# A change to a kernel

A Trainium2 kernel in raw Bass. Each change is traced through the code before it is run; then its result is given, and at the end why.

## The inputs

From the reference program:

~~~python
D_MODEL = 1024
BATCH = 1
SEQ = 256
DEPTH = 2
MLA_HEADS = 8
MLA_NOPE = 64
MLA_ROPE = 32
MLA_V = 64
Q_LORA = 384
KV_LORA = 256
ROPE_BASE = 10000.0
DSA_HEADS = 8
DSA_DIM = 64
IDX_HEADS = 8
IDX_DIM = 32
TOPK_MAX = 256
D_MIX = MLA_HEADS * MLA_V + DSA_HEADS * DSA_DIM
N_EXPERTS = 16
N_GROUPS = 4
EXPERTS_PER_GROUP = N_EXPERTS // N_GROUPS
TOP_K_EXPERTS = 2
GROUP_SCORE_K = 2
D_FF_EXPERT = 512
ALPHA = (2.0 * DEPTH) ** 0.25
BETA = (8.0 * DEPTH) ** -0.25
Q_BLOCK = 128
LN_EPS = 1e-5
RMS_EPS = 1e-6
SPLIT_SIZES = (Q_LORA, KV_LORA, MLA_ROPE, DSA_HEADS * DSA_DIM, DSA_DIM, DSA_DIM,
               IDX_HEADS * IDX_DIM, IDX_DIM, IDX_HEADS)
SPLIT_POINTS = tuple(int(v) for v in np.cumsum(SPLIT_SIZES)[:-1])
IN_COLS = int(sum(SPLIT_SIZES))
DSA_V_START = int(sum(SPLIT_SIZES[:5]))
CTX_LEN = 256
GRID_W = 64
N_EVEN = (DEPTH + 1) // 2
N_ODD = DEPTH // 2
DEEPNORM_ALPHA = (2.0 * DEPTH) ** 0.25
DEEPNORM_BETA = (8.0 * DEPTH) ** -0.25
N_MOD = 9
D_FF = 2816
def setup_inputs(seed=0):
    out = dict(first_inputs(seed))
    for name, value in second_inputs(seed + 1).items():
        if name != "x":
            out[name + "_2"] = value
    return out
def setup_inputs(seed=0):
    import zlib
    import numpy as np
    out = dict(_drawn_inputs(seed))
    spreads = {}
    factors = {'q_norm_g': 8.0,
     'kv_norm_g': 8.0,
     'router_bias': 4.081,
     'ctx_2': 7.544,
     'c_ctx_2': 3.819,
     'ada_b_2': 6.797,
     'gdn_a_log_2': 8.0,
     'gdn_dt_bias_2': 3.738,
     'gdn_out_norm_2': 33.965,
     'cf_dw_bias_2': 8.0,
     'cf_ln_g_2': 34.213,
     'cf_ln_b_2': 32.575,
     'attn_q_norm_2': 24.559,
     'attn_k_norm_2': 29.685}
    for name, (base, spread) in spreads.items():
        noise = np.random.default_rng([zlib.crc32(name.encode()), seed]).standard_normal(out[name].shape)
        drawn = base * np.exp(spread * noise) if base else spread * noise
        out[name] = __import__('jax').numpy.asarray(drawn.astype(out[name].dtype))
    for name, factor in factors.items():
        out[name] = (out[name] * factor).astype(out[name].dtype)
    return out
~~~

## The kernel

This version passes the check below. Parts that the changes do not touch are left out, as marked.

~~~python
from contextlib import ExitStack
import numpy as np
import concourse.bass as bass
from concourse import mybir
F32 = mybir.dt.float32
F32R = mybir.dt.float32r
ALU = mybir.AluOpType
ACT = mybir.ActivationFunctionType
AXX = mybir.AxisListType.X
P = 128
D = 1024
DC = D // P
# ... lines 13 to 26 left out
GH, GD = 4, 128
GCONV, CCONV = 5, 31
CCH = 4
AH, AKV, AD = 8, 2, 128
# ... lines 31 to 38 left out
UNIT = 2048
# ... lines 40 to 52 left out
MOD_GROUP = 4
# ... lines 54 to 78 left out
class Stage:
    def __init__(self, name, base, marks):
        self.name, self.base, self.u0, self.split_units = name, dict(base), None, None
# ... lines 82 to 86 left out
    def unit(self, i):
        return self.u0 + (i if self.split_units is None else self.split_units[i])
    def v(self, eng, name):
        return self.base[eng] + (name if isinstance(name, int) else self.names[eng][name])
    def one(self, eng, name):
        self.seen[eng] += 1
        assert self.names[eng][name] == self.seen[eng], (self.name, eng, name, self.seen[eng])
        return 1
# ... lines 95 to 109 left out
def build(nc, w, out):
    with ExitStack() as ctx:
# ... lines 112 to 145 left out
        HM = sb("HM", [P, DC, N2])
        AREA = 24000
        area = sb("area", [P, AREA])
        ps = ctx.enter_context(nc.psum_tensor("ps", [P, 8, 512], F32))
        pe_done, act_done, dve_done = sem("pe_done"), sem("act_done"), sem("dve_done")
# ... lines 151 to 213 left out
        RT = HM[:, :, T:N2]
        OT1 = HM[:, :, 0:T]
# ... lines 216 to 222 left out
        Zr, AB, Gg, Bb = s.take(4, 512), s.take(4, 16), s.take(4, 8), s.take(4, 8)
# ... lines 224 to 232 left out
        big = [Y[:].rearrange("p a b -> p (a b)"), HM[:].rearrange("p a b -> p (a b)")]
# ... lines 234 to 249 left out
        OT2 = HM[:, :, 0:T]
        now = {"pe": 0, "act": 0, "dve": 0}
        stages, streams, unit_count = {}, [], [0]
        def stage(name, **marks):
            st = Stage(name, now, marks)
            for k in now:
                now[k] += st.total[k]
            stages[name] = st
            return st
        def stream(st, tensor, n, first, step, width=UNIT, split=False):
            if st.u0 is None:
                st.u0 = unit_count[0]
            if not split:
                first += st.base["pe"]
            for c in range(n):
                streams.append((lambda picked, c=c: tensor[c], width, lo_done if split else pe_done, first + c * step))
            unit_count[0] += n
        def out_stage(name, tensor):
            stream(stage(name, pe=DC), tensor, DC // 2, 2, 2)
            count["b"] += DC
        def split_out_stage(name, tensor):
            st = stage(name)
            st.h0, st.x0, st.b0 = count["h"], count["x"], count["b"]
            stream(st, tensor, DC // 2, st.h0 + 2, 2, split=True)
            for c in "hxb":
                count[c] += DC
        def ln_stage(name, logits=False):
            st = stage(name, pe=["parts", "mean", "squares", "var"] + ["logits"] * logits,
                       act=[*[f"sq{k}" for k in range(DC)], "squares", "inverse"] + [f"affine{k}" for k in range(DC * logits)],
# ... lines 279 to 298 left out
        def moe_stage(name, l):
            st = stage(name)
            st.layer, st.u0 = l, unit_count[0]
# ... lines 302 to 310 left out
            order_at[st.u0] = st
            st.split_units = [i for i, u in enumerate(MOE_UNITS) if u[1] < 3]
            st.unit_at = {u: st.u0 + i for i, u in enumerate(MOE_UNITS)}
# ... lines 314 to 321 left out
        def ffn_stage(name, segments, wu, wd, n, modulated=None):
            st = stage(name)
# ... lines 324 to 329 left out
            for m in segments:
                for tensor, n in ((wu[c:c + m], m), (wd[c // 2:(c + m) // 2], m // 2)):
                    stream(st, tensor, n, h + 2, 2, split=True)
# ... lines 333 to 335 left out
        L2_ORDER = [*range(GH, 2 * GH), *range(GH)]
# ... lines 337 to 365 left out
                            both(dve, f"inp{i + 1}")
                        if j == 4:
                            both(pe, f"GC{i + 1}")
                        if j == 5:
                            both(dve, f"dec{i + 1}")
                both(pe, f"V{i}")
                if i < 3:
                    both(pe, f"KK{i + 1}")
                    both(act, f"exp{i + 1}")
                both(act, f"vn{i}")
                both(pe, f"O{i}")
                for d in range(2):
                    act += [f"o{i}.{d}"] * (i % 2 == 0) + [f"eg{i + 1}.{d}"] * (i < 3)
            return dict(pe=pe, act=act, dve=dve)
        sites, site_banks, mod_unit_at, sessions = {}, {}, [], []
        def modulation_site(key, n, banks, first_in=None):
            if first_in:
                sessions.append(first_in)
            q0 = len(mod_unit_at)
            sites[key], site_banks[key] = (q0, n, len(sessions)), banks
            assert n % MOD_GROUP == 0, key
            for q in range(q0, q0 + n):
                mod_unit_at.append(unit_count[0])
                streams.append((lambda picked, q=q: w["ada"][q], UNIT, mod_product, q + 1))
                unit_count[0] += 1
        for l in range(DEPTH):
            n = f"b1.{l}."
            st = stage(n + "in", pe=[f"c{c}" for c in range(14)] + ["rows"], act=[f"c{c}" for c in range(14)] + ["rows"])
            stream(st, w["w_in"][l], 7, 2, 2)
            stream(st, w["w_in_rows"][l], 1, 15, 1, DC * 72)
            stage(n + "rms", pe=["I0", "sums"], act=["sq", "inverse", "R0"])
            modulation_site(n + "rms", 4, (2, 3), n + "rms")
            st = stage(n + "up", pe=[f"c{c}" for c in range(10)] + ["rows"], act=[f"c{c}" for c in range(10)] + ["rows"])
            stream(st, w["w_q_up"][l], 2, 3, 3, 3 * QC * P)
            stream(st, w["w_ukv"][l], 1, 11, 1)
            stage(n + "rope", pe=["I1", "swapped"], act=["R1"])
            modulation_site(n + "rope", 4, (2, 3))
            stage(n + "attend", pe=PE_ORDER1, act=ACT_ORDER1, dve=[x for x in DVE_ORDER1 if x[0] not in "habc"])
            for u, m in MOD_IN_ATTEND.items():
                modulation_site(n + u, m, (6, 7))
            out_stage(n + "out", w["w_o"][l])
            ln_stage(n + "ln1", True)
            modulation_site(n + "ln1", 4, (4, 5))
            st = stage(n + "router", pe=["logits", "turn0", "turn1", "counts", "sides", *[f"got{k}" for k in range(DC)]],
                       act=["exp", "turn0", "turn1", "sides", *[f"got{k}" for k in range(DC)]],
                       dve=["groups", "rest0", "order", "select", "rest1", "gates4", "gates"])
            st.x0 = count["x"]
            count["x"] += DC
            modulation_site(n + "router", 4, (7, 1))
            moe_stage(n + "moe", l)
            ln_stage(n + "ln2")
            modulation_site(n + "ln2", 4, (4, 5), n + "ln2")
        for l in range(DEPTH):
            n = f"b2.{l}."
            ffn_stage(n + "ffn0", FF_SEGS, w["ff_up"][l, 0], w["ff_down"][l, 0], N2, (0, 1))
            ln_stage(n + "ln0")
            if l == 0:
                modulation_site(n + "ln0", 4, (4, 5), n + "ln0")
# ... lines 424 to 436 stand in the diff
                modulation_site(n + "scan", 4, (1, 5), n + "scan")
                stage(n + "merge", pe=["turned"], act=["sq", "inverse"], dve=["sums", "ready"])
                modulation_site(n + "merge", 4, (4, 5))
            else:
                order = [f"q{c}" for c in range(AH)] + [f"k{c}" for c in range(AKV)] + ["v"]
                st = stage(n + "in", pe=order, act=order)
                stream(st, w["attn_in"], 5, 2, 2)
                stream(st, w["attn_v"], 1, 11, 1)
                stage(n + "rms", pe=["sums"] + [f"spread{b}" for b in range(6)], act=[f"sq{b}" for b in range(6)] + ["inverse"],
                      dve=["spread"])
                stage(n + "rope", pe=["swapped"])
                stage(n + "attend", pe=PE_ORDER2, act=ACT_ORDER2, dve=DVE_ORDER2)
            if l == 0:
                split_out_stage(n + "out", w["even_out"])
            else:
                out_stage(n + "out", w["attn_out"])
            ln_stage(n + "ln1")
            if l == 0:
                modulation_site(n + "ln1", 4, (4, 5), n + "ln1")
            ffn_stage(n + "ffn1", FF_SEGS, w["ff_up"][l, 1], w["ff_down"][l, 1], N2 if l < DEPTH - 1 else T, (6, 7))
            ln_stage(n + "ln2")
        assert len(mod_unit_at) == DEPTH * MOD_UNITS, len(mod_unit_at)
        def enter(eng, name):
            st = stages[name]
            if st.base["pe"]:
                eng.wait_ge(pe_done, st.base["pe"])
                eng.wait_ge(act_done, st.base["act"])
                eng.wait_ge(dve_done, st.base["dve"])
            return st
        def fl(ap):
            return ap.rearrange("p h k -> p (h k)")
        def fill_ring(sp):
            picked = None
            for u, (source, width, done, value) in enumerate(streams):
                if u in order_at:
                    n = f"b1.{order_at[u].layer}.router"
                    enter(sp, n)
                    sp.dma_start(SLOTS_, w["slots"]).then_inc(slots_in, 16)
                    sp.wait_ge(dve_done, stages[n].v("dve", "order"))
                    picked = [sp.value_load(group_ids[0:1, 0:1], min_val=0, max_val=GROUPS - 1)]
                if u - FIRST_UNITS in order_at:
                    picked += [sp.value_load(group_ids[0:1, k:k + 1], min_val=0, max_val=GROUPS - 1) for k in range(1, GROUPS)]
                if u >= SLOTS:
                    sp.wait_ge(*streams[u - SLOTS][2:])
                sp.dma_start(ring[:, u % SLOTS, 0:width], source(picked)).then_inc(arrived[u % SLOTS], 16)
        def unit_here(pe, u, i=None):
            value = 16 * (u // SLOTS + 1)
            pe.wait_ge(arrived[u % SLOTS], value if i is None else value + 16 * i)
            return ring[:, u % SLOTS, :]
        def dot(pe, dst, pairs, count=None):
            for n, (a, b) in enumerate(pairs):
                ins = pe.matmul(dst, a, b, start=(n == 0), stop=(n == (count or len(pairs)) - 1))
            return ins
        def three(pe, dst, hi, lo, xh, xl, start, stop):
            pe.matmul(dst, hi, xh, start=start, stop=False, skip_group_check=True)
            pe.matmul(dst, hi, xl, start=False, stop=False, skip_group_check=True)
            return pe.matmul(dst, lo, xh, start=False, stop=stop, skip_group_check=True)
        def split_hi(act, st, j, i):
# ... lines 495 to 501 left out
            act.activation(w_hi[:, j % HALVES, :], ring[:, u % SLOTS, (j % 2) * D:(j % 2 + 1) * D], ACT.Copy)\
# ... lines 503 to 582 left out
        def ffn_act(act, name, l, n, src, xh):
# ... lines 584 to 597 left out
            for k in range(DC if name not in FED else 0):
# ... lines 599 to 604 left out
                act.activation(xh[:, k, 0:n], src[:, k, 0:n], ACT.Copy).then_inc(xhi_done, 1)
# ... lines 606 to 705 left out
        def out_pe(pe, name, src, n):
# ... lines 707 to 709 left out
            for d in range(DC):
                wt = unit_here(pe, st.u0 + d // 2)
                o = (d % 2) * D
                dot(pe, ps[:, d, 0:n], [(wt[:, o + k * P:o + (k + 1) * P], src(k)) for k in range(DC)]).then_inc(pe_done, 1)
# ... lines 714 to 747 left out
        def ln_pe(pe, name, n):
# ... lines 749 to 760 left out
            pe.matmul(ps[:, 2, 0:n], mean_of, row[:, 0, 0:n], start=True, stop=True).then_inc(pe_done, st.one("pe", "mean"))
# ... lines 762 to 764 left out
            for k in range(DC):
                pe.wait_ge(act_done, st.v("act", f"sq{k}"))
# ... lines 767 to 769 left out
            pe.matmul(ps[:, 3, 0:n], mean_of, row[:, 1, 0:n], start=True, stop=True).then_inc(pe_done, st.one("pe", "var"))
# ... lines 771 to 785 left out
        def ln_act(act, link, name, n, g, b, follows=None):
            st = enter(act, name)
            split_first(act, split_hi, follows)
            for k in range(DC):
                act.wait_ge(dve_done, st.v("dve", f"centred{k}"))
                act.activation(SQ[:, k, 0:n], Y[:, k, 0:n], ACT.Square).then_inc(act_done, st.one("act", f"sq{k}"))
            act.wait_ge(pe_done, st.v("pe", "squares"))
            act.activation(row[:, 1, 0:n], ps[:, 1, 0:n], ACT.Copy).then_inc(act_done, st.one("act", "squares"))
            act.wait_ge(pe_done, st.v("pe", "var"))
            power(act, link, row[:, 0, 0:n], row[:, 1, 0:n], ps[:, 3, 0:n], 1.0, col("ln_eps")).then_inc(act_done, st.one("act", "inverse"))
# ... lines 796 to 807 left out
        def ln_dve(dve, link, name, n, follows=None):
# ... lines 809 to 811 left out
            dve.wait_ge(pe_done, st.v("pe", "mean"))
# ... lines 813 to 819 left out
            dve.wait_ge(act_done, st.v("act", "inverse"))
# ... lines 821 to 841 left out
        def folded_act(act, name, n):
            st = stages[name]
            at, feeds = FOLDED[name][0], FOLDED[name][4]
            V_ = VM if feeds else HM
            for k in range(DC):
                act.wait_ge(dve_done, st.v("dve", f"scaled{k}"))
                for part, c in halves_of(n):
                    to = x_hi[:, k, c] if feeds else HM[:, k, c]
                    ins = act.activation(to, V_[:, k, c], ACT.Identity, bias=FOLD[:, at, 1, k, part:part + 1])
                ins.then_inc(xhi_done if feeds else hm_done, 1)
        def folded_dve(dve, name, n):
            st = stages[name]
            at, feeds = FOLDED[name][0], FOLDED[name][4]
            V_ = VM if feeds else HM
# ... lines 856 to 882 left out
        def attend_pe(pe, name, order, scores, mix, block_of, S, PT, RB):
# ... lines 884 to 888 left out
            for step in order:
# ... lines 890 to 916 left out
        def attend_act(act, name, order, heads, S, PT, RB):
            st = enter(act, name)
            flat = ps[:].rearrange("p a b -> p (a b)")
            for step in order:
# ... lines 921 to 929 left out
                elif kind == "P":
                    act.wait_ge(pe_done, st.v("pe", f"T{u}"))
                    ins = act.activation(fl(PT[u % 2]), flat[:, 2048:4096], ACT.Copy)
                else:
                    act.wait_ge(pe_done, st.v("pe", f"B{u}"))
                    ins = act.activation(fl(RB[:, u % 2, :, :]), ps[:, 5, :], ACT.Copy)
# ... lines 936 to 939 left out
        def attend_dve(dve, link, name, order, S, heads, scales, masks, RB, mx, inverse, spread_, outs):
# ... lines 941 to 943 left out
            for step in order:
# ... lines 945 to 947 left out
                elif kind in "ab":
# ... lines 949 to 962 left out
                elif kind == "N":
                    dve.wait_ge(act_done, st.v("act", f"E{u}"))
                    link(dve.reciprocal(inverse, total(u, 0, heads)))
                    out_, in_ = spread_(RB[:, u % 2, :, :], inverse)
# ... lines 967 to 972 left out
        def in1_pe(pe, n):
            st = enter(pe, n)
            for c in range(14):
                wt = unit_here(pe, st.u0 + c // 2)
# ... lines 977 to 979 left out
                dot(pe, ps[:, c % 8, 0:T], [(wt[:, o + k * P:o + (k + 1) * P], X[:, k, 0:T]) for k in range(DC)])\
                    .then_inc(pe_done, st.one("pe", f"c{c}"))
            wt = unit_here(pe, st.u0 + 7)
            pe.wait_ge(act_done, st.v("act", "c7"))
            for t in range(TT):
                ins = dot(pe, ps[:, 6 + t, 0:72], [(X[:, k, t * P:(t + 1) * P], wt[:, k * 72:(k + 1) * 72]) for k in range(DC)])
            ins.then_inc(pe_done, st.one("pe", "rows"))
            pe.drain().then_inc(pe_done, 1)
        def copy_marked(act, st, bank, pairs, mark):
            act.wait_ge(pe_done, st.v("pe", mark))
            for dst, src in pairs:
                ins = act.activation(dst, src, ACT.Copy)
            ins.then_inc(act_done, st.one("act", mark))
        def in1_act(act, n):
# ... lines 994 to 996 left out
            for c, dst in enumerate(plain):
                copy_marked(act, st, c % 8, [(dst, ps[:, c % 8, 0:T])], f"c{c}")
            act.wait_ge(pe_done, st.v("pe", "rows"))
            for t in range(TT):
                act.activation(IW[:, t, :], ps[:, 6 + t, 0:H], ACT.Copy, scale=H ** -0.5)
                ins = act.activation(DV[:, t, :], ps[:, 6 + t, H:H + VD], ACT.Copy)
            ins.then_inc(act_done, st.one("act", "rows"))
            act.drain().then_inc(act_done, 1)
        def rms1_pe(pe, n):
            st = enter(pe, n)
            index_scores(pe, 0).then_inc(pe_done, st.one("pe", "I0"))
            pe.wait_ge(act_done, st.v("act", "sq"))
            dot(pe, ps[:, 0, 0:T], [(mean_of, HM[:, k, 0:T]) for k in range(QC)])
            dot(pe, ps[:, 1, 0:T], [(mean_of, HM[:, QC + k, 0:T]) for k in range(KVC)]).then_inc(pe_done, st.one("pe", "sums"))
            modulation(pe, n, site_banks[n])
            pe.drain().then_inc(pe_done, 1)
        def rms1_act(act, link, n):
            st = enter(act, n)
            act.activation(HM[:, 0:QC, 0:T], QA, ACT.Square)
            act.activation(HM[:, QC:QC + KVC, 0:T], KVA, ACT.Square).then_inc(act_done, st.one("act", "sq"))
            act.wait_ge(pe_done, st.v("pe", "sums"))
            act.activation(row[:, 1, 0:T], ps[:, 0, 0:T], ACT.Ln, scale=float(D) / Q_LORA, bias=col("rms_eps"))
            link(act.activation(row[:, 1, T:N2], ps[:, 1, 0:T], ACT.Ln, scale=float(D) / KV_LORA, bias=col("rms_eps")))
            act.activation(row[:, 0, :], row[:, 1, :], ACT.Exp, scale=-0.5).then_inc(act_done, st.one("act", "inverse"))
# ... lines 1021 to 1023 left out
        def rms1_dve(dve, link, n, l):
            st = enter(dve, n)
            dve.wait_ge(act_done, st.v("act", "inverse"))
# ... lines 1027 to 1031 left out
        def up1_pe(pe, n):
            st = enter(pe, n)
            modulation_kept(pe, n[:-2] + "rms")
            for c in range(6):
                wt = unit_here(pe, st.u0 + c // 3)
                o = (c % 3) * QC * P
                dot(pe, ps[:, c, 0:T], [(wt[:, o + k * P:o + (k + 1) * P], QA[:, k, :]) for k in range(QC)])\
                    .then_inc(pe_done, st.one("pe", f"c{c}"))
            wt = unit_here(pe, st.u0 + 2)
            for c in range(6, 10):
# ... lines 1042 to 1044 left out
                dot(pe, ps[:, c % 8, 0:T], [(wt[:, o + k * P:o + (k + 1) * P], KVA[:, k, :]) for k in range(KVC)])\
                    .then_inc(pe_done, st.one("pe", f"c{c}"))
            pe.wait_ge(act_done, st.v("act", "c3"))
            for t in range(TT):
                ins = dot(pe, ps[:, 2 + t, :], [(KVA[:, k, t * P:(t + 1) * P], wt[:, 1024 + k * 512:1024 + (k + 1) * 512])
# ... lines 1050 to 1052 left out
        def up1_act(act, n):
            st = enter(act, n)
            for c in range(6):
                copy_marked(act, st, c, [(QN[:, c, :] if c < 4 else QR[:, c - 4, :], ps[:, c, 0:T])], f"c{c}")
            for c in range(4):
                copy_marked(act, st, (c + 6) % 8, [(KN[:, c, :], ps[:, (c + 6) % 8, 0:T])], f"c{c + 6}")
            act.wait_ge(pe_done, st.v("pe", "rows"))
            ins = act.activation(V, ps[:, 2:2 + TT, :], ACT.Copy)
# ... lines 1061 to 1075 left out
        def rope1_dve(dve, link, n):
# ... lines 1077 to 1080 left out
            link(dve.tensor_tensor(HM[:, 0:3, 0:T], ps[:, 0:2, :].rearrange("p a (b t) -> p (a b) t", b=2)[:, 0:3, :], outer(con("sin32"), 3), ALU.mult))
            dve.tensor_tensor(QR, QR, HM[:, 0:2, 0:T], ALU.add)
            dve.tensor_tensor(KR, KR, HM[:, 2, 0:T], ALU.add)
# ... lines 1084 to 1104 left out
        def tile(t):
            return slice(t * P, (t + 1) * P)
# ... lines 1107 to 1140 left out
        def spread1(out_, inverse):
            return (out_.rearrange("p b (e d) -> p b e d", e=2),
                    inverse.rearrange("p (e b) -> p b e", e=2).unsqueeze(3).broadcast_to([P, 4, 2, VD]))
        def got_bank(k):
            return k if k < 6 else k - 4
        def router_pe(pe, n):
# ... lines 1147 to 1159 left out
            dot(pe, ps[:, 6, 0:4], [(ones, ing[0]), (ones, ing[1])])
            dot(pe, ps[:, 6, 4:8], [(con("tri0"), ing[0])])
            dot(pe, ps[:, 6, 8:12], [(ones, ing[0]), (con("tri0"), ing[1])]).then_inc(pe_done, st.one("pe", "counts"))
# ... lines 1163 to 1173 left out
            for k in range(DC):
# ... lines 1175 to 1178 left out
                dot(pe, ps[:, got_bank(k), 0:SLOT_N], [(x_[:, t, k * P:(k + 1) * P], S_r[:, t, 0:SLOT_N]) for x_ in (XT_hi, XT_lo) for t in range(TT)])\
                    .then_inc(pe_done, st.one("pe", f"got{k}"))
            pe.drain().then_inc(pe_done, 1)
        def router_act(act, n, follows):
            st = enter(act, n)
            act.activation(row[0:E_N, 0, 0:T], ps[0:E_N, 6, 0:T], ACT.Exp, scale=-1.0).then_inc(act_done, st.one("act", "exp"))
            for k in range(DC):
                act.activation(m_hi[:, k, :], X[:, k, 0:T], ACT.Copy).then_inc(xhi_done, 1)
            for t in range(TT):
                act.wait_ge(pe_done, st.v("pe", f"turn{t}"))
                act.activation(XT_hi[:, t, :].rearrange("p (a b) -> p a b", a=2), ps[:, 2 + 2 * t:4 + 2 * t, :], ACT.Copy)\
                   .then_inc(act_done, st.one("act", f"turn{t}"))
            copy, g = lambda out_, in_: act.activation(out_, in_, ACT.Copy), sites[n][0] // MOD_GROUP
            modulation_rows(act, copy, site_banks[n], g)
            act.wait_ge(pe_done, st.v("pe", "sides"))
            for r, m in enumerate(SIDE_ROWS):
                ins = act.activation(ST_[0:m, r, :], ps[0:m, 7 - r // 2, (r + 1) % 2 * T:((r + 1) % 2 + 1) * T], ACT.Copy)
# ... lines 1196 to 1198 left out
            for k in range(DC):
                act.wait_ge(pe_done, st.v("pe", f"got{k}"))
                act.activation(XG[:, k, :], ps[:, got_bank(k), 0:SLOT_N], ACT.Copy).then_inc(act_done, st.one("act", f"got{k}"))
# ... lines 1202 to 1204 left out
        def router_dve(dve, link, n, l, follows):
# ... lines 1206 to 1244 left out
            sq = lambda i: M4[:, i, :].rearrange("p (a b) -> p a b", a=4)
# ... lines 1246 to 1248 left out
            link(dve.tensor_tensor(sq(1), outer(key, 4), inner(key, 4), ALU.is_gt))
            link(dve.tensor_reduce(place, sq(1), AXX, ALU.add))
            link(dve.tensor_tensor(sq(2), outer(place, 4), inner(con("count4"), 4), ALU.is_equal))
            dve.tensor_tensor(sq(4), sq(2).rearrange("p k g -> p g k"), outer(con("rank_base"), 4), ALU.mult)
            link(dve.tensor_tensor(sq(3), sq(2), outer(con("count4"), 4), ALU.mult))
            link(dve.tensor_reduce(pick_, sq(3), AXX, ALU.add))
            dve.tensor_copy(group_ids[:], pick_).then_inc(dve_done, st.one("dve", "order"))
# ... lines 1256 to 1258 left out
            link(dve.tensor_reduce(base, sq(4), AXX, ALU.add))
# ... lines 1260 to 1289 left out
        def moe_pe(pe, n):
# ... lines 1291 to 1319 left out
            def gates():
# ... lines 1321 to 1326 left out
                for r, (a, m) in enumerate(zip(RANK_AT, SIDE_ROWS)):
                    ins = dot(pe, ps[0:m, 6, 4 * r:4 * r + 4], [(S_[:, t, a:a + m], M4[:, 7, 4 * t:4 * t + 4]) for t in range(TT)])
                ins.then_inc(gates_up, 1)
            def up_third(i):
                if i:
                    pe.wait_ge(third_copied, st.layer * PAIRS + i)
                for hh, kind in enumerate("AB"):
                    wt = unit_here(pe, st.unit_at[kind, 3, i])
                    for q in range(4):
                        k = 4 * hh + q
                        for e in range(2):
                            at = q * N2 + e * T
                            ins = pe.matmul(ps[64 * e:64 * e + 64, 2, 0:T], XG[:, k, SPLIT_SLOTS:SLOT_N], wt[:, at:at + T],
# ... lines 1340 to 1346 left out
            def down_third(i):
                pe.wait_ge(third_copied, st.layer * PAIRS + i + 1)
                wt = unit_here(pe, st.unit_at["D", 3, i])
                for f in range(2):
                    for e in range(2):
                        ins = pe.matmul(ps[64 * e:64 * e + 64, 3, :], HT3[:, i % 2, f, :], wt[:, f * D + e * 512:f * D + (e + 1) * 512],
# ... lines 1353 to 1431 left out
        def moe_act(act, n):
# ... lines 1433 to 1441 left out
            def third_copy(i):
# ... lines 1443 to 1445 left out
                act.activation(HT3[:, i % 2, :, :].rearrange("p a b -> p (a b)"), ps[:, 2, T:T + P], ACT.Copy).then_inc(third_copied, 1)
            for i in range(PAIRS):
# ... lines 1448 to 1456 left out
                if i == 0:
                    act.wait_ge(gates_up, st.layer + 1)
                    act.activation(gate_b[:].rearrange("p (a b) t -> p a (b t)", a=2), ps[:, 4:6, :], ACT.Copy)
                    act.activation(GS, ps[:, 6, 0:12].rearrange("p (a b) -> p a b", b=4), ACT.Copy).then_inc(gates_in, 1)
# ... lines 1461 to 1463 left out
                if i == 0:
                    act.activation(xg_hi[:], XG[:, :, 0:SPLIT_SLOTS], ACT.Copy).then_inc(slots_hi, 1)
# ... lines 1466 to 1469 left out
            act.activation(YR[:, 2, 0:512], ps[:, 3, :], ACT.Copy).then_inc(back_act, 1)
# ... lines 1471 to 1473 left out
            def rows_out(r):
                act.wait_ge(half_used, st.h0 + HALF_AT["D", 1 + r, PAIRS - 1] + 2)
                m = RANK_SLOTS[r]
                act.activation(YR[0:m, r, 0:512], ps[0:m, 2, :], ACT.Copy).then_inc(back_act, 1)
            def copied(i):
                m = RANK_SLOTS[i // PAIRS]
                act.wait_ge(small_turned, st.s0 + i + 1)
                act.activation(e_hi[:, 2 * (i % 2):2 * (i % 2) + 2, 0:m], ps[:, i % 2, 0:T].rearrange("p (a b) -> p a b", a=2)[:, :, 0:m], ACT.Copy)\
# ... lines 1482 to 1579 left out
        def modulation_product(pe, banks, g):
            if g:
                pe.wait_ge(mod_copied, g)
            for r in range(MOD_GROUP):
                wt = unit_here(pe, mod_unit_at[g * MOD_GROUP + r])
                for t in range(4):
                    h, j = divmod(t, 2)
                    ins = pe.matmul(ps[32 * t:32 * t + 32, banks[0], :], cond32[:, 4 * h + r, :], wt[:, t * 512:(t + 1) * 512],
# ... lines 1588 to 1595 left out
            ins.then_inc(mod_turned, 1)
        def modulation_kept(pe, key):
            q0, n, session = sites[key]
            pe.wait_ge(mod_kept, (q0 + n) // MOD_GROUP)
        def modulation_copies(eng, copy, key):
            q0, n, session = sites[key]
            banks = site_banks[key]
            for g in range(q0 // MOD_GROUP, (q0 + n) // MOD_GROUP):
                modulation_rows(eng, copy, banks, g)
                modulation_keep(eng, copy, banks, g)
        def modulation_rows(eng, copy, banks, g):
            eng.wait_ge(mod_product, (g + 1) * MOD_GROUP)
            if g:
                eng.wait_ge(mod_turned, g)
            copy(mod_rows, ps[:, banks[0], :]).then_inc(mod_copied, 1)
        def modulation_keep(eng, copy, banks, g):
            eng.wait_ge(mod_turned, g + 1)
            if g:
                eng.wait_ge(mod_added, g)
            turned = ps[:, banks[1], :].rearrange("p (b h j x) -> p h j b x", b=4, h=2, j=2)
            copy(mod_flat[:, 8 * g:8 * g + 8, :].rearrange("p (j b) e -> p j b e", j=2), turned[:, 0, :, :, 0:2])
            copy(mod_half, turned[:, 1, :, :, 0:2]).then_inc(mod_kept, 1)
        def act_copies(act, key):
            modulation_copies(act, lambda out_, in_: act.activation(out_, in_, ACT.Copy), key)
        def modulation_pool(pool):
            started = 0
            pool.wait_ge(act_step, 1)
            for key, (q0, n, session) in sites.items():
                if session > started:
                    started = session
                    enter(pool, sessions[session - 1])
                    pool.tensor_copy(cond32.rearrange("p k (a b) -> p k a b", b=2), condT[:].unsqueeze(2).broadcast_to([P, DC, 16, 2]))\
                        .then_inc(mod_cond, 1)
                for g in range(q0 // MOD_GROUP, (q0 + n) // MOD_GROUP):
                    pool.wait_ge(mod_kept, g + 1)
                    raw = mod_flat[:, 8 * g:8 * g + 8, :]
                    pool.tensor_tensor(raw, raw, small_part[:].rearrange("p (c e) -> p c e", e=2), ALU.add).then_inc(mod_added, 1)
                    pool.wait_ge(mod_added, g + 1)
                    l, c0 = divmod(8 * g, N_MOD * DC)
                    a = COLS[f"adab{l}"][0] + c0
                    pool.tensor_tensor(raw, raw, inner(cols[:, a:a + 8], 2), ALU.add)
                    if c0 + 8 == N_MOD * DC:
                        pool.drain()
                        for m in (1, 4, 7):
                            pool.tensor_scalar(MD[:, l, m, :, :], MD[:, l, m, :, :], 1.0, None, ALU.add)
                        for m in (2, 8):
                            pool.tensor_scalar(MD[:, l, m, :, :], MD[:, l, m, :, :], 0.5, None, ALU.mult)
                        pool.drain().then_inc(mod_ready, 1)
        def in2_pe(pe, n):
            st = stages[n]
            def chunk(c, k):
                if c == 0:
                    pe.wait_ge(hm_done, k + 1)
                return HM[:, k, :]
            def z_unit(u):
                wt = unit_here(pe, st.u0 + 11 + u)
                for t in range(4):
# ... lines 1653 to 1659 stand in the diff
                    modulation_kept(pe, n[:-2] + "ln0")
                if c >= 8:
                    pe.wait_ge(act_done, st.v("act", f"c{c - 8}"))
# ... lines 1663 to 1673 stand in the diff
            z_unit(0).then_inc(pe_done, st.one("pe", "z0"))
            for c in range(2 * GH):
                pe.wait_ge(act_done, st.v("act", f"sq{c}"))
                i, j = divmod(c, 4)
                ins = pe.matmul(ps[32 * j:32 * j + 32, 7, :], con("pick32", 32 * i, 32), Y[:, c, :], start=i == 0, stop=i == 1,
                                tile_position=(0, 32 * j), skip_group_check=True)
            ins.then_inc(pe_done, st.one("pe", "sums"))
            pe.wait_ge(act_done, st.v("act", "sq"))
            dot(pe, ps[:, 6, :], [(mean_of, VAL[:, c, :]) for c in range(CCH)]).then_inc(pe_done, st.one("pe", "var"))
            z_unit(1).then_inc(pe_done, st.one("pe", "z"))
            pe.wait_ge(act_done, st.v("act", "ab"))
            pe.wait_ge(act_done, st.v("act", "inverse"))
            for at, c in enumerate(L2_ORDER):
                i, j = divmod(c, 4)
                if at >= 4:
                    pe.wait_ge(dve_done, st.v("dve", f"l2.{L2_ORDER[at - 4]}"))
                pe.matmul(ps[:, 4 + at % 4, :], sel_c[32 * j:32 * j + 32, i, :], row[32 * j:32 * j + 32, 0, :], start=True, stop=True,
                          tile_position=(32 * j, 0)).then_inc(pe_done, st.one("pe", f"spread{c}"))
            pe.drain().then_inc(pe_done, 1)
        def seqs(ap):
            return ap.rearrange("p (s t) -> p s t", s=2)
        def in2_act(act, link, n):
            st = enter(act, n)
            for i in range(CCH):
                c = 2 * i
                copy_marked(act, st, c, [(VAL[:, i, :], ps[:, c, :])], f"c{c}")
                act.wait_ge(pe_done, st.v("pe", f"c{c + 1}"))
                if i > 1:
                    act.wait_ge(dve_done, st.v("dve", f"g{i - 2}"))
# ... lines 1703 to 1709 stand in the diff
                act.wait_ge(act_done, st.v("act", f"silu{c}"))
# ... lines 1711 to 1716 stand in the diff
            act.wait_ge(pe_done, st.v("pe", "var"))
            power(act, link, tmp[:, 0, :], tmp[:, 1, :], ps[:, 6, :], float(D) / (CCH * P), col("ln_eps"))\
                .then_inc(act_done, st.one("act", "inverse"))
            tables_silu(act)
            for c in range(2 * GH, 12):
                act.wait_ge(dve_done, st.v("dve", f"conv{c}"))
                act.activation(QKV[:, c, :], QKV[:, c, :], ACT.Silu)
            act.wait_ge(pe_done, st.v("pe", "z"))
            act.activation(Zr, ps[:, 0:4, :], ACT.Silu).then_inc(act_done, st.one("act", "z"))
            act.drain().then_inc(act_done, 1)
        def in2_dve(dve, link, n):
            st = enter(dve, n)
            hc, hl = GCONV // 2, CCONV // 2
            dve.memset(CI[:, :, :, 0:hc].rearrange("p a b c -> p (a b) c"), 0.0)
            dve.memset(CI[:, :, :, hc + T:].rearrange("p a b c -> p (a b) c"), 0.0)
            dve.memset(GL[:, :, :, 0:hl].rearrange("p a b c -> p (a b) c"), 0.0)
            dve.memset(GL[:, :, :, hl + T:].rearrange("p a b c -> p (a b) c"), 0.0)
            dve.tensor_copy(sel_c, inner(con("sel32"), P))
            def glu(i):
                dve.wait_ge(act_done, st.v("act", f"c{1 + 2 * i}"))
                dve.tensor_tensor(GL[:, i, :, hl:hl + T], seqs(VAL[:, i, :]), seqs(SGt[:, i % 2, :]), ALU.mult)\
                   .then_inc(dve_done, st.one("dve", f"g{i}"))
            glu(0)
            for c in range(CCH):
                if c < CCH - 1:
                    glu(c + 1)
                dve.wait_ge(dve_done, st.v("dve", f"g{c}"))
                o = seqs(CF[:, c, :])
                link(dve.tensor_scalar(o, GL[:, c, :, 0:T], col("cconv", c * CCONV), col("cbias", c), ALU.mult, ALU.add))
                for k in range(1, CCONV):
                    ins = dve.scalar_tensor_tensor(o, GL[:, c, :, k:k + T], col("cconv", c * CCONV + k), o, ALU.mult, ALU.add)
                    if k < CCONV - 1 or c < CCH - 1:
                        link(ins)
            ins.then_inc(dve_done, st.one("dve", "cf"))
            for c in range(12):
                if c == 2 * GH:
                    dve.wait_ge(pe_done, st.v("pe", "mean"))
                    dve.scalar_tensor_tensor(CF, outer(ps[:, 5, :], CCH), -float(D) / (CCH * P), CF, ALU.mult, ALU.add)\
                       .then_inc(dve_done, st.one("dve", "centred"))
                o = seqs(QKV[:, c, :])
                dve.wait_ge(act_done, st.v("act", f"c{c + 8}"))
                link(dve.tensor_scalar(o, CI[:, c, :, 0:T], col("gconv", c * GCONV), None, ALU.mult))
                for k in range(1, GCONV):
                    ins = dve.scalar_tensor_tensor(o, CI[:, c, :, k:k + T], col("gconv", c * GCONV + k), o, ALU.mult, ALU.add)
                    if k < GCONV - 1:
                        link(ins)
                ins.then_inc(dve_done, st.one("dve", f"conv{c}"))
            for c in L2_ORDER:
                dve.wait_ge(pe_done, st.v("pe", f"spread{c}"))
                if c < GH:
                    ins = dve.scalar_tensor_tensor(QKV[:, c, :], QKV[:, c, :], GD ** -0.5, ps[:, 4 + c % 4, :], ALU.mult, ALU.mult)
                else:
                    ins = dve.tensor_tensor(QKV[:, c, :], QKV[:, c, :], ps[:, 4 + c % 4, :], ALU.mult)
                ins.then_inc(dve_done, st.one("dve", f"l2.{c}"))
            dve.drain().then_inc(dve_done, 1)
        def pick(c, n):
            return con("pick", 11 - c, n)
        spread_c = Y[:, 0:3, :].rearrange("p a b -> p (a b)").rearrange("p (c q) -> p c q", q=P)
        def rows_pe(pe, n):
# ... lines 1776 to 1789 left out
            ins.then_inc(pe_done, st.one("pe", "sums"))
            pe.drain().then_inc(pe_done, 1)
        def rows_act(act, link, n):
            st = enter(act, n)
            act.activation(gp[:, 0, 32:40], col("alog", 0, 8), ACT.Exp)
            act.activation(AB[:, :, 8:16], AB[:, :, 8:16], ACT.Exp, scale=-1.0)
            act.wait_ge(dve_done, st.v("dve", "dt"))
            act.activation(gp[:, :, 16:24], gp[:, :, 8:16], ACT.Exp).then_inc(act_done, st.one("act", "exp"))
            for t in range(4):
                for i, kind in enumerate("kv"):
                    act.wait_ge(pe_done, st.v("pe", f"{kind}{t}"))
                    dst = (rowK, rowV)[i]
                    act.activation(dst[:, t, :, :].rearrange("p a b -> p (a b)"), ps[:, 2 * t + i, :], ACT.Copy)\
                       .then_inc(act_done, st.one("act", f"{kind}{t}"))
            act.wait_ge(dve_done, st.v("dve", "sums"))
            act.activation(grown_flat, decays_flat, ACT.Exp).then_inc(act_done, st.one("act", "sums"))
            act.drain().then_inc(act_done, 1)
        def rows_dve(dve, link, n):
            st = enter(dve, n)
            x, neg, e, m = [gp[:, :, 8 * i:8 * i + 8] for i in range(4)]
            link(dve.tensor_tensor(x, AB[:, :, 0:8], outer(col("dtb", 0, 8), 4), ALU.add))
# ... lines 1811 to 1822 left out
            link(dve.tensor_scalar(AB[:, :, 8:16], AB[:, :, 8:16], 1.0, None, ALU.add))
            dve.reciprocal(Bb, AB[:, :, 8:16])
# ... lines 1825 to 1827 left out
            dve.wait_ge(pe_done, st.v("pe", "sums"))
            link(dve.tensor_copy(decays_flat[:, 0:64], ps[:, 0, 0:64]))
            dve.tensor_tensor(decays_flat[:, 64:96], decays_flat[:, 32:64], decays_flat[:, 0:32], ALU.subtract)\
               .then_inc(dve_done, st.one("dve", "sums"))
            dve.tensor_tensor(CF, CF, outer(tmp[:, 0, :], CCH), ALU.mult)
            dve.wait_ge(act_done, st.v("act", "sums"))
# ... lines 1834 to 1837 left out
        def scan_pe(pe, n):
            st = enter(pe, n)
            g = sites[n][0] // MOD_GROUP
            def four(bank, left, right, mark):
                for h in range(GH):
                    ins = pe.matmul(ps[:, bank, HEADS[h]], left(h), right(h), start=True, stop=True)
                ins.then_inc(pe_done, st.one("pe", mark))
# ... lines 1845 to 1908 left out
        def scan_act(act, link, n):
            st = enter(act, n)
            g = sites[n][0] // MOD_GROUP
            copy = lambda out_, in_: act.activation(out_, in_, ACT.Copy)
# ... lines 1913 to 1927 left out
            for i in range(4):
                if i == 0:
                    modulation_keep(act, copy, site_banks[n], g)
                for j in range(1, LEVELS):
# ... lines 1932 to 1934 left out
                    for d in range(2 if j == 1 else 0):
# ... lines 1936 to 1938 left out
                        for h in range(GH):
                            ins = act.activation(DN[d]["Ks"][:, h, :], rowK[:, t, h, :], ACT.Copy, scale=grown[:, 2, d, t, h:h + 1])
# ... lines 1941 to 1943 left out
                for d in range(2):
                    t = ORDER[d][i]
                    act.wait_ge(pe_done, st.v("pe", f"V{i}.{d}"))
                    for h in range(GH):
                        ins = act.activation(DN[d]["vn"][:, h, :], ps[:, 4 * d + 3, HEADS[h]], ACT.Copy,
# ... lines 1949 to 2043 left out
        def merge_act(act, link, n):
            st = enter(act, n)
            flat = OR.rearrange("p a b c -> p (a b c)")
            act.activation(Yf[:, 0:2048], flat, ACT.Square).then_inc(act_done, st.one("act", "sq"))
            act.wait_ge(dve_done, st.v("dve", "sums"))
            power(act, link, small2[:, 0:16], small2[:, 16:32], small2[:, 0:16], 1.0 / GD, col("rms_eps"))\
                .then_inc(act_done, st.one("act", "inverse"))
            act_copies(act, n)
            for k in range(GH, DC):
                act.activation(x_hi[:, k, :], CF[:, k - GH, :], ACT.Copy).then_inc(xhi_done, 1)
# ... lines 2054 to 2056 left out
            for k in range(GH):
                act.activation(x_hi[:, k, :], ps[:, k, :], ACT.Copy).then_inc(xhi_done, 1)
            split_first(act, split_hi, follows, 2)
            act.drain().then_inc(act_done, 1)
        def merge_dve(dve, link, n):
            st = enter(dve, n)
            o3 = OR.rearrange("p a b c -> p (a b) c")
            dve.wait_ge(act_done, st.v("act", "sq"))
            dve.tensor_reduce(small2[:, 0:16], Yf[:, 0:2048].rearrange("p (a c) -> p a c", c=P), AXX, ALU.add)\
               .then_inc(dve_done, st.one("dve", "sums"))
            dve.wait_ge(act_done, st.v("act", "inverse"))
# ... lines 2068 to 2088 left out
        def in3_pe(pe, n):
            st = stages[n]
            def chunk(c, k):
                if c == 0:
                    pe.wait_ge(hm_done, DC + k + 1)
                return HM[:, k, :]
            for c in range(AH + AKV):
                wt = unit_here(pe, st.u0 + c // 2)
# ... lines 2097 to 2100 left out
                dot(pe, ps[:, c % 8, 0:m], ((wt[:, o + k * P:o + (k + 1) * P], chunk(c, k)[:, 0:m]) for k in range(DC)), DC)\
                    .then_inc(pe_done, st.one("pe", name))
            wt = unit_here(pe, st.u0 + 5)
            pe.wait_ge(act_done, st.v("act", "q5"))
            for t in range(4):
                ins = dot(pe, ps[:, 2 + t, 0:AKV * AD], [(HM[:, k, tile(t)], wt[:, k * 256:(k + 1) * 256]) for k in range(DC)])
            ins.then_inc(pe_done, st.one("pe", "v"))
            pe.drain().then_inc(pe_done, 1)
        def in3_act(act, n):
            st = enter(act, n)
            for c in range(AH):
                copy_marked(act, st, c, [(AQ[:, c, :], ps[:, c, 0:T])], f"q{c}")
            for c in range(AKV):
                copy_marked(act, st, c, [(AK[:, c, :], ps[:, c, :])], f"k{c}")
            copy_marked(act, st, 2, [(AV, ps[:, 2:6, 0:AKV * AD])], "v")
# ... lines 2116 to 2120 left out
        def rms3_pe(pe, n):
            st = enter(pe, n)
            for c in range(HEADS3):
                if c % 2 == 0:
                    pe.wait_ge(act_done, st.v("act", f"sq{c // 2}"))
                ins = pe.matmul(ps[0:HEADS3, 0, 0:T], pick(c, HEADS3), squares3[:, c, :], start=(c == 0), stop=(c == HEADS3 - 1))
            ins.then_inc(pe_done, st.one("pe", "sums"))
            pe.wait_ge(dve_done, st.v("dve", "spread"))
            pe.wait_ge(act_done, st.v("act", "inverse"))
            for c in range(HEADS3):
                ins = pe.matmul(ps[:, c // 2, (c % 2) * T:(c % 2 + 1) * T], spread_c[0:HEADS3, c, :], row[0:HEADS3, 0, 0:T],
                                start=True, stop=True)
                if c % 2:
                    ins.then_inc(pe_done, st.one("pe", f"spread{c // 2}"))
            pe.drain().then_inc(pe_done, 1)
        def rms3_act(act, link, n):
            st = enter(act, n)
            for b in range(6):
                act.activation(squares3[:, 2 * b:2 * b + 2, :], heads3[:, 2 * b:2 * b + 2, :], ACT.Square)\
                   .then_inc(act_done, st.one("act", f"sq{b}"))
            act.wait_ge(pe_done, st.v("pe", "sums"))
            power(act, link, row[0:HEADS3, 0, 0:T], row[0:HEADS3, 1, 0:T], ps[0:HEADS3, 0, 0:T], 1.0 / AD, col("rms_eps")[0:HEADS3])\
                .then_inc(act_done, st.one("act", "inverse"))
            act.drain().then_inc(act_done, 1)
        def rms3_dve(dve, link, n):
            st = enter(dve, n)
            dve.tensor_copy(spread_c, inner(con("ident", 0, 12), P)).then_inc(dve_done, st.one("dve", "spread"))
            for b in range(6):
                dve.wait_ge(pe_done, st.v("pe", f"spread{b}"))
# ... lines 2150 to 2176 left out
        def mix2(pe, u, PT):
            g_ = u % AKV
            for h in range(4):
                ins = dot(pe, ps[:, 4, h * P:(h + 1) * P], [(AV[:, s_, g_ * AD:(g_ + 1) * AD], PT[:, h * 4 + s_, :]) for s_ in range(4)])
            return ins
        def spread2(out_, inverse):
            return out_, inner(inverse, P)
# ... lines 2184 to 2368 left out
def chunks_of(wt):
    k, n = wt.shape[0] // P, wt.shape[1] // P
    return wt.reshape(k, P, n, P).transpose(2, 1, 0, 3).reshape(n, P, k * P)
def rows_of(wt):
    k, n = wt.shape[0] // P, wt.shape[1]
    return wt.reshape(k, P, n).transpose(1, 0, 2).reshape(P, k * n)
# ... lines 2375 to 2379 left out
def spread(v):
    return np.broadcast_to(v.reshape(1, -1), (P, v.size))
def lay_out(a):
# ... lines 2383 to 2396 left out
        both = np.stack([a[k][l].reshape(E_N, 2, HALVES, P, 2, T) for k in ("w_gate", "w_up")])
        mu.append(both.transpose(2, 1, 5, 4, 3, 0, 6).reshape(2, 2 * E_N, P, UNIT))
        md.append(grouped(a["w_down"][l].reshape(MOE_CH, P, D), 2))
    w.update(w_in=np.stack(w_in), w_in_rows=np.stack(rows_), w_q_up=np.stack(qup), w_ukv=np.stack(ukv), w_o=np.stack(wo),
             moe_up=np.stack(mu), moe_down=np.stack(md))
    both = np.concatenate(list(a["ada_w_2"]), axis=1).reshape(2, MOD_GROUP, P, DEPTH * MOD_UNITS // MOD_GROUP, 2, 512)
# ... lines 2403 to 2407 left out
    qkv, z, ab, val, gate = np.split(a["even_w_in_2"][0], [3 * GH * GD, 4 * GH * GD, 4 * GH * GD + 4 * GH,
# ... lines 2409 to 2411 left out
    w["even_ab"] = rows_of(ab)[None]
    w["even_z"] = np.stack([rows_of(z[0:D // 2]), rows_of(z[D // 2:])])
# ... lines 2414 to 2431 left out
    c["rbias"], c["alog"], c["dtb"] = spread(a["router_bias"]), spread(a["gdn_a_log_2"][0]), spread(a["gdn_dt_bias_2"][0])
    c["outn"], c["rw"] = spread(a["gdn_out_norm_2"][0]), rows_of(a["router_w"])
# ... lines 2434 to 2454 left out
~~~

## The check

Each version is built for the chip and then run in the instruction-level simulator with its race detector on. The run must end, and the outputs must be finite and agree with the reference within bounds. A version can fail by a data race, a semaphore race, a deadlock, NaN or inf, wrong values, a read of memory that it has not written, or a refusal by the build. The simulator fills memory that was never written with NaN and refuses most reads of bytes that still belong to an earlier tile. The race detector takes semaphore waits and drains, with what follows from them, as order. Queue order serves between TensorE's matmuls and transposes, except in the row-tile case below; on another engine it does not order a compute instruction's write after an earlier compute instruction's read, whatever the distance. It also counts as data races, when nothing orders them, two engines on one PSUM bank and 32-partition quadrant, reads included; two matmuls from different row tiles of one tiling mode into one bank and quadrant; and two Pool instructions in which different Q7 cores both read or both write the same 16 partitions, the cores being counted from each operand's start partition. A wait on an engine's compute instruction covers its earlier compute instructions. Most reads of SBUF or PSUM bytes last written under another tensor's name are refused, padding included.

## Change 1, to the kernel above

~~~diff
--- before.py
+++ after.py
@@ -424,13 +424,13 @@
             stage(n + "mod1")
             if l == 0:
                 order = [f"c{c}" for c in range(20)]
-                st = stage(n + "in", pe=order + ["ab", "mean", "z0", "sums", "var", "z"] + [f"spread{c}" for c in L2_ORDER],
-                           act=order + ["ab"] + [x for c in range(2 * GH) for x in (f"silu{c}", f"sq{c}")] + ["sq", "l2", "inverse", "z"],
+                st = stage(n + "in", pe=order + ["mean", "z0", "sums", "var", "z"] + [f"spread{c}" for c in L2_ORDER],
+                           act=order + [x for c in range(2 * GH) for x in (f"silu{c}", f"sq{c}")] + ["sq", "ab", "l2", "inverse", "z"],
                            dve=["g0", "g1", "g2", "g3", "cf"] + [f"conv{c}" for c in range(8)] + ["centred"]
                            + [f"conv{c}" for c in range(8, 12)] + [f"l2.{c}" for c in L2_ORDER])
                 stream(st, w["even_in"], 10, 2, 2)
-                stream(st, w["even_ab"], 1, 21, 1, DC * 16)
-                stream(st, w["even_z"], 2, 23, 3)
+                stream(st, w["even_ab"], 1, 22, 1, DC * 16)
+                stream(st, w["even_z"], 2, 22, 3)
                 stage(n + "rows", pe=["k0", "v0", "k1", "v1", "k2", "v2", "k3", "v3", "sums"],
                       act=["exp", "k0", "v0", "k1", "v1", "k2", "v2", "k3", "v3", "sums"], dve=["dt", "gate", "sums"])
                 stage(n + "scan", **scan_marks())
@@ -1653,7 +1653,11 @@
                     for k in range(4):
                         ins = pe.matmul(ps[:, t, :], HM[:, 4 * u + k, tile(t)], wt[:, k * 512:(k + 1) * 512],
                                         start=(u == 0 and k == 0), stop=(u == 1 and k == 3))
-                return ins
+                        if u == 0:
+                            for e in range(2 * k, 2 * k + 2):
+                                mark = pe.matmul(ps[:, 4, t * 16:t * 16 + 16], HM[:, e, tile(t)], wt_ab[:, e * 16:e * 16 + 16],
+                                                 start=e == 0, stop=e == DC - 1)
+                return ins if u else mark
             for c in range(20):
                 wt = unit_here(pe, st.u0 + c // 2)
                 if c == 4:
@@ -1663,11 +1667,8 @@
                 o = (c % 2) * D
                 dot(pe, ps[:, c % 8, :], ((wt[:, o + k * P:o + (k + 1) * P], chunk(c, k)) for k in range(DC)), DC)\
                     .then_inc(pe_done, st.one("pe", f"c{c}"))
-            wt = unit_here(pe, st.u0 + 10)
-            pe.wait_ge(act_done, st.v("act", "c15"))
-            for t in range(4):
-                ins = dot(pe, ps[:, 4, t * 16:t * 16 + 16], [(HM[:, k, tile(t)], wt[:, k * 16:k * 16 + 16]) for k in range(DC)])
-            ins.then_inc(pe_done, st.one("pe", "ab"))
+            wt_ab = unit_here(pe, st.u0 + 10)
+            pe.wait_ge(act_done, st.v("act", "c13"))
             pe.wait_ge(dve_done, st.v("dve", "cf"))
             dot(pe, ps[:, 5, :], [(mean_of, CF[:, c, :]) for c in range(CCH)]).then_inc(pe_done, st.one("pe", "mean"))
             pe.wait_ge(act_done, st.v("act", "c19"))
@@ -1703,7 +1704,6 @@
                 act.activation(SGt[:, i % 2, :], ps[:, c + 1, :], ACT.Sigmoid).then_inc(act_done, st.one("act", f"c{c + 1}"))
             for c in range(12):
                 copy_marked(act, st, c % 8, [(CI[:, c, :, 2:2 + T], seqs(ps[:, c % 8, :]))], f"c{c + 8}")
-            copy_marked(act, st, 4, [(AB.rearrange("p a b -> p (a b)"), ps[:, 4, 0:64])], "ab")
             for c in range(2 * GH):
                 act.wait_ge(dve_done, st.v("dve", f"conv{c}"))
                 act.activation(QKV[:, c, :], QKV[:, c, :], ACT.Silu).then_inc(act_done, st.one("act", f"silu{c}"))
@@ -1711,6 +1711,8 @@
                 act.activation(Y[:, c, :], QKV[:, c, :], ACT.Square).then_inc(act_done, st.one("act", f"sq{c}"))
             act.wait_ge(dve_done, st.v("dve", "centred"))
             act.activation(VAL, CF, ACT.Square).then_inc(act_done, st.one("act", "sq"))
+            act.wait_ge(pe_done, st.v("pe", "z0"))
+            act.activation(AB.rearrange("p a b -> p (a b)"), ps[:, 4, 0:64], ACT.Copy).then_inc(act_done, st.one("act", "ab"))
             tables_log_exp(act)
             act.wait_ge(pe_done, st.v("pe", "sums"))
             power(act, link, row[:, 0, :], row[:, 1, :], ps[:, 7, :], 1.0, col("rms_eps")).then_inc(act_done, st.one("act", "l2"))
~~~

### Trace

1. The hunks, in order.
- Mark lists of stage `b2.0.in`: PE loses "ab"; ACT moves "ab" from after c19 to after "sq".
- Stream release values: `even_ab` 21 becomes 22; `even_z` (23, step 3) becomes (22, step 3). Ring slots and pe_done are touched.
- `z_unit`: eight ab matmuls per token tile t go into `ps[:, 4, t*16:t*16+16]` during u == 0, and the return value becomes `ins if u else mark`.
- `in2_pe`: the separate ab block goes, with its increment; `wt_ab` is fetched early; the ACT wait c15 becomes c13.
- `in2_act`: the early `copy_marked(... "ab")` goes; a copy of bank 4 to AB follows "sq", after a wait for PE z0.

2. PE marks against the assertion in `one`. The list now gives c0..c19 = 1..20, mean 21, z0 22, sums 23, var 24, z 25, spreads 26 to 33. The code increments twenty times in the c loop, then `"mean"`, `z_unit(0).then_inc(... "z0")`, `"sums"`, `"var"`, `z_unit(1)` with "z", then the spreads in `L2_ORDER`. One mark and one increment left together, so the stage total and every later base agree. Names and order match.

3. ACT marks. c0..c19 = 1..20, then silu0, sq0 to silu7, sq7 = 21..36, "sq" 37, "ab" 38, "l2" 39, "inverse" 40, "z" 41. In the code the Square into VAL increments "sq", the next line increments "ab", then `tables_log_exp` and the power for "l2". The body of `tables_log_exp` is left out, but its place relative to the marks is unaltered. The sequence holds.

4. Ring release. Is the `even_ab` slot refilled too early? Its last reader is now the t = 3, k = 3, e = 7 matmul inside `z_unit(0)`. That instruction is `mark`, and it carries z0 = 22, which is the new release value. The first z unit is last read at t = 3, k = 3, one instruction group earlier; MATMULs complete in program order, so 22 covers it too. The second z unit releases at 22 + 3 = 25 = z. Had 21 been kept, release would come at mean, before the reads; the diff moved it. No early refill.

5. Does holding the ab slot longer block the ring? `z_unit(0)` needs units u0+10 and u0+11 resident together. `fill_ring` loads u0+11 after `streams[u - SLOTS][2:]`. With any SLOTS of two or more that is an earlier unit, released at a c mark or before; SLOTS itself is left out, but the indexing `u % SLOTS` and the wait on `streams[u - SLOTS]` are taken here to imply a deep ring. The unit waiting for z0 is u0+10+SLOTS, beyond what z0 needs. For the second z unit, u0+12, the predecessor is u0+12-SLOTS, at latest u0+10 at SLOTS = 2, which is released by z0 before `z_unit(1)`. No cycle appears.

6. Loop by hand, u = 0.
- t = 0, k = 0: z matmul into bank 0 with start; then e = 0 (start) and e = 1 into bank 4 columns 0..15.
- k = 1: e = 2, 3; k = 2: e = 4, 5; k = 3: e = 6, 7, stop at 7.
- t = 2 uses bank 2 and columns 32..47; t = 3 ends with columns 48..63.

All eight chunks of HM are used with `wt_ab[:, e*16:e*16+16]`, the last being 112..127, within the DMA width DC*16 = 128. The removed code used the same pairs in the same order, so sums are identical.

7. Do the starts destroy open sums? The Trainium skill's PSUM page says `first_mm` clears the written bits over the whole 2 KiB bank for the quadrants written, leaving data alone. The ab start for t = 1 clears bits of bank 4, where t = 0's group is already finished with e = 7, so only data that stays is affected. The z groups stay open from u = 0 to u = 1 in banks 0..3, and the ab starts touch only bank 4; mean, sums and var use 5, 7 and 6. No group loses its bits.

8. Names and the return. `wt_ab` is assigned in `in2_pe` before `z_unit(0)` is called, so the closure finds it. In `z_unit(1)`, `mark` is unbound, but `ins if u else mark` does not evaluate it. The matmul takes SBUF operands, PSUM output [128, 16] of full height; legal as the removed one was: same operands, same destination.

9. Is the weaker wait enough for bank 5? Mean writes `ps[:, 5, :]`. Chunks using bank 5 are c5 and c13. ACT reads c13 with `copy_marked(act, st, c % 8, ...)` at c = 5, mark c13. The new wait is exactly that mark, and the DVE wait for "cf" is kept. Ordered.

10. Bank 4 on the writing side. The last earlier user is c12, read by ACT at mark c12. Bank 4 is now first written in `z_unit(0)`, after `pe.wait_ge(act_done, st.v("act", "c19"))`, which also covers c16..c19 in banks 0..3. What else leaned on the removed c15? Bank 6 is next written by var after "sq" (37), and bank 7 by sums after sq0 (22); both lie beyond c15 = 16. Nothing is left uncovered.

11. Bank 4 on the reading side. ACT waits for z0, whose carrier is the last ab matmul. While ACT reads bank 4, PE may run sums (bank 7), var (bank 6), z (banks 0..3): different banks. The next PE writer of bank 4 is the first spread, at 4 + at % 4 with at = 0, behind `pe.wait_ge(act_done, st.v("act", "ab"))` and "inverse". DVE reads bank 4 only after a spread mark. No two engines meet there.

12. Waiting cycles. ACT reaches "ab" after "centred"; centred needs PE mean, which needs c13 and cf. PE z0 needs c19 from ACT, long before. PE sums needs sq0..sq7, before "ab" on ACT; PE var needs "sq" = 37, issued before ACT waits for z0. z0 precedes sums on PE. DVE conv8..11 need only c16..c19. Every edge points backwards.

13. AB's bytes. They are taken with `s.take(4, 16)`; the late write has no reader inside this stage. The printed readers, `rows_act` and `rows_dve`, start with `enter`, waiting on the whole stage including ACT's drain. The layout's other overlays are left out; within the take order AB is separate from Zr, Gg and Bb. Copy into AB from `ps[:, 4, 0:64]` covers exactly the 64 columns written, so nothing unwritten is read.

14. Weighing. No fault was met. The riskiest new access is ACT's late read of bank 4 against ab writes and the following spreads; it is closed by the z0 mark on the final ab matmul and by PE's wait on "ab". The residual doubt is the unseen layout and ring depth. The forecast is a pass.

Verdict before the run: it passes the check (chance of passing: 93 in 100).

### Result

The version passed the check.

## Why change 1 passed

A near version failed with a data race:

~~~text
PsumBankConflict: PSUM bank conflict (core 0): PE WRITE(ps) and the earlier Activation READ(ps) both use PSUM bank 5, partitions 0-31, and nothing orders them: the earlier instruction is Activation instruction #887 and engine PE is only synchronized with Activation instructions through #885.
Prior Instruction I-3939 : ACT Activation wait:S[pe_done]>=193 out=[dt.float32@area_set+2602:[[24000, 128], [260, 2], [1, 256]]] in=[dt.float32@ps_set+2560:[[4096, 128], [1, 512]], 0, 1, 0] func=ActivationFunctionType.Copy  update:S[act_done]++1
[cut]
~~~

From that version to this one:

~~~diff
--- before.py
+++ after.py
@@ -1669,4 +1669,5 @@
                     .then_inc(pe_done, st.one("pe", f"c{c}"))
             wt_ab = unit_here(pe, st.u0 + 10)
+            pe.wait_ge(act_done, st.v("act", "c13"))
             pe.wait_ge(dve_done, st.v("dve", "cf"))
             dot(pe, ps[:, 5, :], [(mean_of, CF[:, c, :]) for c in range(CCH)]).then_inc(pe_done, st.one("pe", "mean"))
~~~

The place most easily broken is bank 5 before "mean". `copy_marked(act, st, c % 8, ...)` reads it for c13 (c = 5), and "mean" then writes `ps[:, 5, :]`. Before the change `pe.wait_ge(act_done, st.v("act", "c15"))` stood ahead of "mean" and covered that read. It left with the ab block, and `pe.wait_ge(act_done, st.v("act", "c13"))` takes its place.

The near version differs only by lacking that line. Its message has Activation reading ps at 2560, which is 5 × 512, bank 5, and writing at 2602; with two rows of 260 per chunk that is 5 × 520 + 2, so CI chunk 5, the c13 copy. PE was ordered only through Activation #885, while the reader is #887. That fits the loop wait for `c{c - 8}`: c19 waits for c11, and c12 and c13 are two copies later. The DVE wait for "cf" reaches ACT only through g3 and c7. The PE writer is not named; it is likely the first "mean" matmul.

Chip behaviour of either version: not run.

The trace in hindsight. The forecast was right. Step 9 decided it: c5 and c13 are the bank 5 chunks, and the new wait is c13's mark; the near run confirms that without it nothing orders that read. Step 12 is false in "DVE conv8..11 need only c16..c19": at `c == 2 * GH` the DVE also waits for PE "mean" (21) before conv8, though "mean" precedes z0, so no cycle follows. Step 5 rested on a guess, "imply a deep ring", as SLOTS is left out, and step 13 leaned on left-out overlays; the pass settles both for the simulator. Step 14 named bank 4 as riskiest, while the run shown concerns bank 5.

To carry over. When a block with a semaphore wait is removed, list each later PSUM write in the same queue that relied on that wait, and check that the last reader of its bank, here c13 for bank 5, is still waited for.
